# A change to a kernel

A Trainium2 kernel in raw Bass. Each change is traced through the code before it is run; then its result is given, and at the end why.

## The inputs

From the reference program:

~~~python
D_MODEL = 1024
BATCH = 1
SEQ = 512
DEPTH = 1
D_MIX = D_MODEL
HEAD_DIM = 64
GDN_HEADS = (D_MIX // 2) // HEAD_DIM
GDN_WIDTH = GDN_HEADS * HEAD_DIM
CONV_K = 4
CHUNK = 64
SWA_Q_HEADS = (D_MIX // 2) // HEAD_DIM
SWA_KV_HEADS = 2
SWA_GROUP = SWA_Q_HEADS // SWA_KV_HEADS
SWA_Q_WIDTH = SWA_Q_HEADS * HEAD_DIM
SWA_KV_WIDTH = SWA_KV_HEADS * HEAD_DIM
WINDOW = 128
BLOCK = 128
ROPE_THETA = 10000.0
N_GROUPS = 4
EXPERTS_PER_GROUP = 8
N_EXPERTS = N_GROUPS * EXPERTS_PER_GROUP
TOP_K = 2
D_EXPERT = D_MODEL // 4
EPS = 1e-6
IN_WIDTHS = (GDN_WIDTH, GDN_WIDTH, GDN_WIDTH, GDN_WIDTH, GDN_HEADS, GDN_HEADS,
             SWA_Q_WIDTH, SWA_KV_WIDTH, SWA_KV_WIDTH)
IN_WIDTH = sum(IN_WIDTHS)
MIX_OUT_WIDTH = GDN_WIDTH + SWA_Q_WIDTH
HEAD_DIM_2 = 128
HEADS_PER_GROUP = 4
DILATED_GROUPS = ((128, 1), (512, 4), (2048, 16))
N_GROUPS_2 = 3
N_ATTN_HEADS = N_GROUPS_2 * HEADS_PER_GROUP
ATTN_QKV_WIDTH = N_ATTN_HEADS * HEAD_DIM_2
BAND_BLOCK = 128
LRU_WIDTH = D_MODEL
def setup_inputs(seed=0):
    out = dict(first_inputs(seed))
    for name, value in second_inputs(seed + 1).items():
        if name != "x":
            out[name + "_2"] = value
    return out
def setup_inputs(seed=0):
    import zlib
    import numpy as np
    out = dict(_drawn_inputs(seed))
    spreads = {}
    factors = {'q_norm': 5.17,
     'k_norm': 5.405,
     'sinks': 63.76,
     'b_group': 22.529,
     'b_router': 7.832,
     'lru_b_x_2': 8.0,
     'lru_b_a_2': 8.0,
     'ffn2_norm_post_2': 3.785}
    for name, (base, spread) in spreads.items():
        noise = np.random.default_rng([zlib.crc32(name.encode()), seed]).standard_normal(out[name].shape)
        drawn = base * np.exp(spread * noise) if base else spread * noise
        out[name] = __import__('jax').numpy.asarray(drawn.astype(out[name].dtype))
    for name, factor in factors.items():
        out[name] = (out[name] * factor).astype(out[name].dtype)
    return out
~~~

## The kernel

This version passes the check below. Parts that the changes do not touch are left out, as marked.

~~~python
from contextlib import ExitStack
import numpy as np
import concourse.bass as bass
from concourse import mybir
F32 = mybir.dt.float32
F32R = mybir.dt.float32r
I32 = mybir.dt.int32
U32 = mybir.dt.uint32
BF16 = mybir.dt.bfloat16
ALU = mybir.AluOpType
ACT = mybir.ActivationFunctionType
AX_X = mybir.AxisListType.X
P = 128
T = 512
D = 1024
NT = T // P
KD = D // P
HD = 64
H = 8
# ... lines 20 to 39 left out
def constants():
# ... lines 41 to 43 left out
    parts = {
# ... lines 45 to 49 left out
        "cumsum": (p <= c) & same,
# ... lines 51 to 61 left out
    half = HD // 2
# ... lines 63 to 91 left out
POSITION_CONSTANTS, WHERE = constants()
def build(nc, a, const_dram, out):
    ctx = ExitStack()
    with ctx:
# ... lines 96 to 102 left out
        SUCCESSOR = {
# ... lines 104 to 122 left out
            "h2_low": ("g_squares", 1), "w_split": ("g_ready", 1), "w_row_ps": ("g_sums", 1), "w_row": ("w_qT", NPAIR), "iota_wide": ("ada_sums", 5),
# ... lines 124 to 137 left out
        def S(name):
            if name in SUCCESSOR:
                return S(SUCCESSOR[name][0])
            if name not in sems:
                sems[name] = ctx.enter_context(nc.semaphore(name))
            return sems[name]
        tally = {}
        def nxt(e, name, by=1):
            key = (str(e.engine), name)
            tally[key] = tally.get(key, before(name)) + by
            e.wait_ge(S(name), tally[key])
        n_const = POSITION_CONSTANTS.shape[1]
        n_keep = WHERE["bucket0"][0]
        K = sb("constants", [P, n_keep])
        def con(name):
            at, n = WHERE[name]
            return K[:, at:at + n]
# ... lines 155 to 167 left out
        A = sb("arena", [P, ARENA])
# ... lines 169 to 174 left out
        for name, shape in tensors[:-1] + [("hid_high", [P, HID]), ("hid_low", [P, HID]), ("between", [P, HI_AT - 2 * HID]),
                                           ("hT_high", [P, KD * T])]:
            split[name] = typed.enter_context(nc.sbuf_tensor(name + "_split", shape, F32R))
        typed.close()
        for name, shape in tensors[:-1] + [("low_end", [P, 8192]), ("expert_out", [P, 8192]), ("small_end", [P, 2616]),
                                           ("places", [P, 4096]), ("h2_low", [P, 4096])]:
            view = ctx.enter_context(nc.sbuf_tensor(name + "_moe", shape, F32R))
            split.setdefault(name, view)
        bank = [ctx.enter_context(nc.psum_tensor(f"bank{i}", [P, 512], F32)) for i in range(8)]
        def region(at, width, pattern=None, base=None, **kw):
            r = (A if base is None else base)[:, at:at + width]
            return r.rearrange(pattern, **kw) if pattern else r
# ... lines 187 to 267 left out
        n_first = WHERE["zero"][0] + 1
        def sp_small(sp):
            sp.dma_start(K[:, 0:n_first], const_dram[:, 0:n_first]).then_inc(S("ident_loaded"), 16)
# ... lines 271 to 278 left out
        def sp_const(sp):
            sp.dma_start(K[:, n_first:n_keep], const_dram[:, n_first:n_keep]).then_inc(S("const_loaded"), 16)
# ... lines 281 to 283 left out
        def act_small(act):
            at, _ = WHERE["bucket0"]
# ... lines 286 to 360 left out
        def act_ada2(act, u):
            if u % 2 == 0:
                nxt(act, "ada_ps")
                act.activation(ada_row[0:1, :], bank[7][0:1, 0:256], ACT.Copy).then_inc(S("ada_taken"), 1)
# ... lines 365 to 402 left out
        def act_hT(act, scale, shift):
            nxt(act, "mod_ready")
            for k in range(KD):
                nxt(act, "x_turned")
                if k % 2 == 0:
# ... lines 408 to 410 left out
                    act.activation(h_hi[:, k, :], hT[:, k, :], ACT.Copy).then_inc(S("h_high"), 1)
# ... lines 412 to 420 left out
        def dve_hT(dve, scale, shift):
            for k in range(KD):
# ... lines 423 to 428 left out
                dve.tensor_tensor(h_lo[:, k, :], hT[:, k, :], h_hi[:, k, :].bitcast(F32), ALU.subtract)\
# ... lines 430 to 459 left out
        h_hi = region(16384 - HID, 4096, "p (k t) -> p k t", base=split["hid_low"], t=T)
        h_lo = split["hT"]
        P1_HI = [region(6144, 2048, base=split["hid_high"]), region(8192, 2048, base=split["hid_high"]),
                 region(12288 - HID, 2048, base=split["hid_low"]), region(14336 - HID, 2048, base=split["hid_low"])]
        skv_hi = region(0, 2176, "p (k n) -> p k n", base=split["hid_high"], n=272)
        ab_lo = region(2176, 128, "p (k n) -> p k n", base=split["hid_high"], n=16)
# ... lines 466 to 476 left out
        def act_p1(act, s):
# ... lines 478 to 484 left out
            if s == SKV:
                nxt(act, "wab_loaded", 16)
                act.activation(skv_hi[:, :, 256:272], wab, ACT.Copy)
            act.activation(p1_hi(s, n), slot_view(s, n), ACT.Copy).then_inc(S("p1_high"), 1)
        def p1_low(e, s, done):
# ... lines 490 to 494 left out
            for q in range(parts):
                c = slice(q * k, q * k + k)
                i = e.tensor_tensor(p1_lo(s, n)[:, c, :], w[:, c, :], p1_hi(s, n)[:, c, :].bitcast(F32), ALU.subtract)
            if s == SKV:
                i = e.tensor_tensor(ab_lo, wab, skv_hi[:, :, 256:272].bitcast(F32), ALU.subtract)
# ... lines 500 to 659 left out
        def act_qkv(act, g, banks):
            for t in range(NT):
                nxt(act, "qkv_turned")
                act.activation(qkv[:, t, 512 * g:512 * g + 512], bank[banks[t]][:, :], ACT.Copy)\
# ... lines 664 to 687 left out
        q_T = region(0, 2048, "p (j t) -> p j t", base=hflat, t=T)
        k_T = region(2048, 1024, "p (g t) -> p g t", base=hflat, t=T)
# ... lines 690 to 705 left out
        def dve_angles(dve):
# ... lines 707 to 715 left out
            dve.tensor_scalar(turns, turns, ROUND, None, ALU.subtract)
# ... lines 717 to 744 left out
        def dve_rope(dve, t):
            half = HD // 2
            for heads, src in ((H, sq4[:, t]), (2, sk3[:, t, :].rearrange("p (h e) -> p h e", e=HD))):
# ... lines 748 to 751 left out
                base = 27472 if heads == H else 28496
                u = [region(base + heads * half * i, heads * half, "p (h f) -> p h f", f=half) for i in range(4)]
# ... lines 754 to 759 left out
                if heads == H:
                    dve.tensor_tensor(x1, u[0], u[1], ALU.subtract)
                    dve.tensor_tensor(x2, u[2], u[3], ALU.add)
                else:
                    for i in range(2):
                        dve.tensor_tensor(kk[:, t, :, i, 0:half], u[0], u[1], ALU.subtract)
# ... lines 766 to 788 left out
        def act_swa_turn(act):
            nxt(act, "w_turned")
            for g in range(2):
                act.activation(k_T[:, g, :], bank[2 + g][:, :], ACT.Copy)
# ... lines 793 to 883 left out
        def act_swa(act):
# ... lines 885 to 894 left out
            def copy(u):
# ... lines 896 to 899 left out
                act.activation(PwT[:, u % 2, :, 0:w],
                               bank[4 + u % 2][:, :].rearrange("p (i k) -> p i k", i=2)[:, :, 0:w], ACT.Copy)
                act.drain().then_inc(S("w_pT_ready"), 1)
            def take(n):
                act.wait_ge(S("w_values"), NPAIR * (n + 1))
                act.activation(mixed[:, n, 512:1024], bank[6][:, :], ACT.Copy).then_inc(S("w_o_taken"), 1)
# ... lines 906 to 932 left out
        TT, attnT = ([region(2048 * i + 512 * b, 512, unit_of, base=hflat, c=P) for b in range(4)] for i in range(2))
        Tm, Xs = ([region(1024 * i + 512 * b, 512, unit_of, base=ring[:, GDN_SLOT, :], c=P) for b in range(2)]
# ... lines 935 to 978 left out
        def dve_gdn_prep(dve):
# ... lines 980 to 982 left out
            dve.tensor_tensor(g_kdec, bank[6][:, 32:64].rearrange("p (t h) -> p t h", t=NT), g_G, ALU.subtract)\
# ... lines 984 to 1025 left out
        def pe_gdn_sums(pe):
            nxt(pe, "g_ready")
            g = g_g.rearrange("p t h -> p (t h)")
            for i, name in enumerate(("cumsum", "chunk_all", "chunk0", "chunk1")):
# ... lines 1030 to 1126 left out
        swaT_hi, swaT_lo = (region(2048 * i, 2048, "p (k t) -> p k t", base=split["hid_high"], t=T) for i in range(2))
        gdnT_hi = region(0, 2048, "p (k t) -> p k t", base=split["hT_high"], t=T)
        gdnT_lo = region(12288 - HID, 2048, "p (k t) -> p k t", base=split["hid_low"], t=T)
        wo_hi = {2: split["ring"][:, 2, :].rearrange("p (k n) -> p k n", n=D),
                 3: region(6144, 2 * QKV, "p (k n) -> p k n", base=split["hid_high"], n=QKV)[:, :, 0:D],
                 0: split["ring"][:, GDN_SLOT, :].rearrange("p (k n) -> p k n", n=D),
                 1: region(4096, 2048, "p (k n) -> p k n", base=split["hid_high"], n=D)}
# ... lines 1134 to 1142 left out
        def act_wo(act, i):
            act.wait_ge(loaded[wo_at(i)], 16 * ((FIRST["w_out"] + i) // RING + 1))
            for kk_ in range(2):
                mm = act.activation(wo_hi[i][:, kk_, :], slot_view(FIRST["w_out"] + i, D)[:, kk_, :], ACT.Copy)
            mm.then_inc(S("wo_high"), 1)
        def pool_wo(pool, i, q):
# ... lines 1149 to 1151 left out
            mm = pool.tensor_tensor(wo_lo(i)[:, kk_, c], slot_view(FIRST["w_out"] + i, D)[:, kk_, c],
                                    wo_hi[i][:, kk_, c].bitcast(F32), ALU.subtract)
# ... lines 1154 to 1166 left out
        def pe_end_step(pe, s):
# ... lines 1168 to 1173 left out
            if s == LAST + 2:
                pe_gate(pe, diag1, 2)
# ... lines 1176 to 1178 left out
            if s == LAST + 3:
                pe_swa_part(pe, 2, 2)
                nxt(pe, "gate_taken")
# ... lines 1182 to 1236 left out
        def act_gdn_turned(act, t, b):
            nxt(act, "o_turned")
            act.activation(gdnT_hi[:, :, t * P:(t + 1) * P], bank[b][:, :].rearrange("p (k n) -> p k n", n=P), ACT.Copy)\
               .then_inc(S("o_high"), 1)
        def dve_gdn_turned(dve, t, b):
            nxt(dve, "o_high")
            c = slice(t * P, (t + 1) * P)
            dve.tensor_tensor(gdnT_lo[:, :, c], bank[b][:, :].rearrange("p (k n) -> p k n", n=P),
                              gdnT_hi[:, :, c].bitcast(F32), ALU.subtract).then_inc(S("o_low"), 1)
# ... lines 1246 to 1256 left out
        def act_end_step(act, s):
# ... lines 1258 to 1263 left out
            if s == LAST + 1:
                for k in range(4):
                    nxt(act, "swa_turned")
                    act.activation(swaT_hi[:, k, :], bank[SWA_BANKS[k]][:, :], ACT.Copy).then_inc(S("swa_high"), 1)
# ... lines 1268 to 1294 left out
        def dve_end_step(dve, s):
# ... lines 1296 to 1301 left out
            if s == LAST + 1:
                dve.wait_ge(S("g_Ml"), XAT[N_UNIT - 1, 4])
                dve_gate(dve, diag1, 16)
                for k in range(4):
                    nxt(dve, "swa_high")
                    dve.tensor_tensor(swaT_lo[:, k, :], bank[SWA_BANKS[k]][:, :], swaT_hi[:, k, :].bitcast(F32),
                                      ALU.subtract).then_inc(S("swa_low"), 1)
            if s == LAST + 2:
                dve_o_roots(dve, 0, NT - 1)
                dve_o_norm(dve, 0)
                dve_gate_row(dve, gate1, 2)
# ... lines 1313 to 1388 left out
        def act_gdn(act, first, last):
            for s in range(first, last):
                b = b_step(s)
                if b is not None:
                    t, c = b[0], b[1] // 2
                    rc = slice(64 * c, 64 * c + 64)
                    if b[1] % 2 == 0:
                        act.wait_ge(S("g_v"), 2 * t + c + 1)
                        act.activation(vnew[rc, c, :], bank[6][rc, :], ACT.Copy).then_inc(S("g_vnew"), 1)
                    else:
                        act.wait_ge(S("g_out"), 2 * t + c + 1)
                        act.activation(mixed[rc, t, 0:512], bank[7][rc, :], ACT.Copy).then_inc(S("g_o_taken"), 1)
                w = w_step(s)
                if w is not None:
# ... lines 1403 to 1407 left out
                    act.activation(nwT[r].rearrange("p j c -> p (j c)"), bank[7][r, :], ACT.Copy, scale=-1.0)\
                       .then_inc(S("g_nw"), 1)
                for u in units(s, L0 + 1, L0 + 4):
                    act.wait_ge(S("g_Tt"), TM_AT[u, phase(u, s) - L0] + before("g_Tt"))
                    act.activation(flat(Tm[u % 2]), bank_a(u)[:, :], ACT.Copy).then_inc(S("g_Tm"), 1)
                for u in units(s, TURN, GROW):
                    p, t = phase(u, s), u // 2
                    if p < GROW and u % 2 == 0:
# ... lines 1416 to 1418 left out
                        act.activation(flat((kT, qT)[p]), bank_a(u)[:, :], ACT.Copy).then_inc(S("g_T_even"), 1)
# ... lines 1420 to 1422 left out
                for u in units(s, L0, L0 + 4):
# ... lines 1424 to 1427 left out
                    act.activation(flat(Xs[u % 2]), bank_a(u)[:, :], ACT.Copy).then_inc(S("g_Xs"), 1)
                act_end_step(act, s)
        def pool_gdn(pool):
            nxt(pool, "g_ready")
            for s in range(N_STEP):
# ... lines 1433 to 1443 left out
                for u in units(s, 0, 1):
                    if phase(u, s) == 1:
                        if u:
                            pool.wait_ge(S("g_Grow"), u)
                        pool.tensor_tensor(gU, four(con("cumsum")), parity(g_g, u // 2, u % 2), ALU.mult)\
# ... lines 1449 to 1454 left out
        def dve_gdn(dve, first, last):
            for s in range(first, last):
# ... lines 1457 to 1477 left out
                for u in units(s, TURN, X1):
# ... lines 1479 to 1485 left out
                    if p == GROW:
                        dve.wait_ge(S("g_Grow"), u + 1)
                        dve.tensor_tensor(d, bank_a(u)[:, :].rearrange("p (j c) -> p j c", c=P), parity(g_G, t, g),
                                          ALU.subtract)
                        dve.drain()
                        dve.tensor_scalar(d, d, 0.0, None, ALU.min).then_inc(S("g_diff"), 1)
                    if p == KQ:
                        dve.wait_ge(S("g_decay"), u + 1)
                        dve.tensor_tensor(d, d, four(con("cumsum")), ALU.mult)
# ... lines 1495 to 1506 left out
                        dve.tensor_tensor(tt, four(ident), ml, ALU.subtract).then_inc(S("g_T1"), 1)
                    if p == X1:
# ... lines 1509 to 1516 left out
                        dve.tensor_tensor(Tm[u % 2], four(ident), bank_b(u)[:, :].rearrange("p (j c) -> p j c", c=P),
                                          ALU.subtract).then_inc(S("g_T"), 1)
                for u in units(s, L0, L0 + 4):
# ... lines 1520 to 1522 left out
                    dve.tensor_tensor(flat(TT[u % 4]), flat(TT[u % 4]), bank_b(u)[:, :], ALU.subtract)\
                       .then_inc(S("g_T"), 1)
                dve_end_step(dve, s)
        def dve_gate(dve, dg, m0):
            for k in range(KD):
                i = dve.tensor_scalar(dg[:, k * P:(k + 1) * P], ident, mod[:, m0 + k:m0 + k + 1], None, ALU.mult)
            i.then_inc(S("gate_diag"), 1)
        def pe_gate(pe, dg, b0):
            nxt(pe, "gate_diag")
            for half in range(2):
                mm = pe.matmul(bank[b0 + half][:, :], ones, dg[:, 512 * half:512 * half + 512], start=True, stop=True)
            mm.then_inc(S("gate_row"), 1)
        def dve_gate_row(dve, gate, b0):
            nxt(dve, "gate_row")
            dve.tensor_copy(gate[:, 0:512], bank[b0][:, :])
            dve.tensor_copy(gate[:, 512:D], bank[b0 + 1][:, :])
            dve.drain().then_inc(S("gate_taken"), 1)
# ... lines 1540 to 1595 left out
        h2_high = region(0, 4096, "p (t n) -> p t n", base=split["low_end"], t=NT)
        h2_low = region(0, 4096, "p (t n) -> p t n", base=split["h2_low"], t=NT)
        h2tok = region(8192, 4096, "p (t n) -> p t n", t=NT)
        iota_wide = region(12288, SLOTS_)
        m_G1 = region(4096, 4096, "p (t s) -> p t s", base=split["low_end"], t=NT)
        m_G = region(0, 4096, "p (t s) -> p t s", base=split["places"], t=NT)
        m_xT = region(8192, KD * (SLOTS_ + CAP), "p (k s) -> p k s", k=KD)
        m_yT = region(19000, KD * (SLOTS_ + CAP), "p (k s) -> p k s", k=KD)
        m_GT = region(0, 4096, "p (s t) -> p s t", base=split["low_end"], t=T)
        m_sg = region(28216, 4 * CAP, "p (b f) -> p b f", b=2)
        m_hid = region(28728, 4 * CAP, "p (b f s) -> p b f s", b=2, f=2)
        y_high = region(0, 8192, "p (s n) -> p s n", base=split["expert_out"], n=D)
        y_low = ([region(4096 + 512 * s, 512, base=split["low_end"]) for s in range(4)]
                 + [region(512 * s, 512, base=split["small_end"]) for s in range(4)],
# ... lines 1610 to 1620 left out
        r_v = mr(196, 4)
        r_pg = mr(200, 4)
        r_m1 = mr(204, 4)
        r_m2 = mr(208, 4)
        r_w1 = mr(212, 4)
        r_w2 = mr(216, 4)
        r_ig = mr(224, 32, "p (t e) -> p t e", t=NT)
        r_o1 = mr(256, 32, "p (t e) -> p t e", t=NT)
        r_o2 = mr(288, 32, "p (t e) -> p t e", t=NT)
        r_c = mr(320, 32, "p (t e) -> p t e", t=NT)
        r_sel = mr(384, 128, "p (t e g) -> p t e g", t=NT, g=N_GRP)
        r_E = mr(512, 256, "p (c t e) -> p c t e", c=2, t=NT)
        r_M = mr(768, 128, "p (t e) -> p t e", t=NT)
        r_rank = mr(896, 128, "p (t e) -> p t e", t=NT)
        r_prod = mr(1024, 256, "p (c t e) -> p c t e", c=2, t=NT)
        r_place = mr(1280, 8, "p (c t) -> p c t", c=2)
        r_cnt = mr(1288, 32)
        r_ends = mr(1320, 32)
        r_off = mr(1352, 32)
        r_w = mr(1384, 8, "p (c t) -> p c t", c=2)
        r_wh, r_wl = (region(17440 - 16384 + 1392 + 8 * i, 8, "p (c t) -> p c t", base=split["small_end"], c=2) for i in range(2))
        w_row = mr(0, SLOTS_ + CAP)
        r_offi = mr(1448, 32).bitcast(I32)
        o_expert = mr(1480, 16).bitcast(I32)
        o_place = mr(1496, 16).bitcast(I32)
        o_count = mr(1512, 2).bitcast(I32)
        gate2 = region(7168, D)
        diag2 = region(6144, D)
        def act_router_weights(act):
            for n0, name in ((0, "w_group"), (N_GRP, "w_router")):
                act.dma_start(m_rw[:, :, n0:n0 + a[name].shape[-1]],
                              a[name][0].rearrange("(k p) n -> p k n", p=P)).then_inc(S("rw_loaded"), 16)
        def pe_route(pe):
            for t in range(1, NT):
# ... lines 1655 to 1661 stand in the diff
                pe.matmul(bank[2][:, 32 * (t + 1):P], ones,
# ... lines 1663 to 1669 stand in the diff
                return pe.matmul(bank[n % 8][:, :], part[:, t, k * P:(k + 1) * P],
                                 m_G[:, t, 512 * half:512 * half + 512], start=start, stop=stop)
            for t in range(NT):
                nxt(pe, "r_G")
                for n in range(8):
                    gather(n, h2_high, t, t == 0, False)
            nxt(pe, "h2_low", NT)
            for n in range(8):
                for t in range(NT):
                    mm = gather(n, h2_low, t, False, t == NT - 1)
                mm.then_inc(S("m_x_ps"), 1)
            for n in range(8, 2 * KD):
                nxt(pe, ("m_x_even", "m_x_odd")[n % 2])
                for part in (h2_high, h2_low):
                    for t in range(NT):
                        mm = gather(n, part, t, part is h2_high and t == 0, part is h2_low and t == NT - 1)
                mm.then_inc(S("m_x_ps"), 1)
            nxt(pe, "w_split")
            for half in range(2):
                nxt(pe, ("m_x_even", "m_x_odd")[half])
                terms = [(t, c, w) for t in range(NT) for c in range(2) for w in (r_wh, r_wl)]
                for i, (t, c, w) in enumerate(terms):
                    mm = pe.matmul(bank[half][:, :], w[:, c, t:t + 1].broadcast_to([P, P]),
                                   (m_G, m_G1)[c][:, t, 512 * half:512 * half + 512],
# ... lines 1694 to 1701 left out
                for t in range(NT):
                    mm = pe.transpose(bank[s][:, t * P:(t + 1) * P], m_G[:, t, s * P:(s + 1) * P].bitcast(F32), ident)
                mm.then_inc(S("r_C_turned"), 1)
            nxt(pe, "r_CT_even", 4)
            nxt(pe, "r_CT_odd", 4)
        def pe_h2(pe, t):
            for k in range(KD):
                mm = pe.transpose(bank[2 * t + k // 4][:, (k % 4) * P:(k % 4 + 1) * P],
                                  hT[:, k, t * P:(t + 1) * P], ident)
            mm.then_inc(S("h2_turned"), 1)
        def act_h2(act, t):
            nxt(act, "h2_turned")
            for half in range(2):
                c = slice(512 * half, 512 * half + 512)
                act.activation(h2tok[:, t, c], bank[2 * t + half][:, :], ACT.Copy)
                act.activation(h2_high[:, t, c], bank[2 * t + half][:, :], ACT.Copy)
            act.drain().then_inc(S("h2_ready"), 1)
        def act_route(act):
            nxt(act, "r_gmax")
            act.activation(r_a, r_a, ACT.Exp)
            act.drain().then_inc(S("r_gexp"), 1)
            act_h2(act, 1)
            act_h2(act, 2)
            nxt(act, "r_diff")
# ... lines 1726 to 1731 stand in the diff
            nxt(act, "m_x_ps")
            for n in range(0, 8, 2):
                s = (2 + n) % 8
                nxt(act, "r_C_turned", 2 if n else 1)
                act.activation(m_GT[:, s, :], bank[s][:, :], ACT.Copy).then_inc(S("r_CT_even"), 1)
        def dve_first_of(dve, dst, values, best, tie, n, tmp):
            shape = [P, NT, n]
            dve.tensor_tensor(tmp, values, best.unsqueeze(2).broadcast_to(shape), ALU.is_equal)
            dve.drain()
            dve.tensor_tensor(tmp, tmp, con(tie).unsqueeze(1).broadcast_to(shape), ALU.mult)
            dve.drain()
            dve.tensor_reduce(r_v, tmp, AX_X, ALU.max)
            dve.drain()
            dve.tensor_tensor(dst, tmp, r_v.unsqueeze(2).broadcast_to(shape), ALU.is_equal)
            dve.drain()
        def dve_route(dve):
            nxt(dve, "r_logits")
            at = ROWS["b_group"][0]
            dve.tensor_tensor(r_lg, bank[0][:, 0:NT * NR].rearrange("p (t n) -> p t n", t=NT),
                              rows[:, at:at + NR].unsqueeze(1).broadcast_to([P, NT, NR]), ALU.add)
            dve.drain().then_inc(S("r_taken"), 1)
            groups = r_lg[:, :, 0:N_GRP]
            dve.tensor_reduce(r_m, groups, AX_X, ALU.max)
            dve.drain()
            dve.tensor_tensor(r_a, groups, r_m.unsqueeze(2).broadcast_to([P, NT, N_GRP]), ALU.subtract)\
# ... lines 1757 to 1772 left out
            dve.tensor_tensor(r_m2, r_m2, r_m1, ALU.subtract).then_inc(S("r_diff"), 1)
# ... lines 1774 to 1794 left out
            dve.tensor_reduce(r_cnt, bank[2][:, P:2 * P].rearrange("p (t e) -> p e t", t=NT), AX_X, ALU.add)
            dve.drain()
            dve.tensor_tensor_scan(r_ends, r_cnt, r_cnt, 0.0, ALU.add, ALU.bypass)
            dve.drain()
            dve.tensor_tensor(r_off, r_ends, r_cnt, ALU.subtract)
            dve.drain()
            dve.tensor_copy(r_offi, r_off)
            dve.tensor_tensor(r_rank, bank[2][:, 0:128].rearrange("p (t e) -> p t e", t=NT),
                              r_off.unsqueeze(1).broadcast_to([P, NT, N_EXP]), ALU.add)
            dve.drain()
            for c in range(2):
                dve.tensor_tensor(r_prod[:, c], r_E[:, c], r_rank, ALU.mult)
            dve.drain()
            dve.tensor_reduce(r_place, r_prod, AX_X, ALU.add)
            dve.drain()
            nxt(dve, "iota_wide")
            for t in range(NT):
                dve.tensor_scalar(m_G1[:, t, :], iota_wide, r_place[:, 0, t:t + 1], None, ALU.is_equal)
                dve.drain()
                dve.scalar_tensor_tensor(m_G[:, t, :], iota_wide, r_place[:, 1, t:t + 1], m_G1[:, t, :].bitcast(F32),
                                         ALU.is_equal, ALU.add).then_inc(S("r_G"), 1)
            dve.tensor_copy(r_w[:, 0, :], r_w2)
            dve.tensor_tensor(r_w[:, 1, :], r_w1, r_w2, ALU.subtract)
            dve.drain()
# ... lines 1819 to 1824 stand in the diff
                dve.tensor_copy(m_xT[:, k, 512:1024], bank[(2 * k + 1) % 8][:, :]).then_inc(S("m_x_odd"), 1)
            dve.memset(w_row[:, SLOTS_:SLOTS_ + CAP], 0.0)
            nxt(dve, "w_row_ps", 2)
            for half in range(2):
                i = dve.tensor_copy(w_row[:, 512 * half:512 * half + 512], bank[half][:, :])
            i.then_inc(S("w_row"), 1)
            for n in range(1, 8, 2):
                s = (2 + n) % 8
                nxt(dve, "r_C_turned", 2)
                dve.tensor_copy(m_GT[:, s, :], bank[s][:, :]).then_inc(S("r_CT_odd"), 1)
        def pool_route(pool):
            pool.wait_ge(S("slots_used"), FIRST["w_out"] + 4)
# ... lines 1837 to 1846 stand in the diff
        def flat_rows(w, e, n):
            rows_ = w.shape[1]
            return w.rearrange("e k n -> (e k) n")[bass.ds(e * rows_, rows_), :].rearrange("(k p) n -> p k n", p=P)
        def sp_gate_up(sp, e, b):
            if not (isinstance(e, int) and e < 2):
                sp.wait_ge(S("gu_used"), e - 1)
            sp.dma_start(gu[b][:, 0], flat_rows(w_gate, e, F_EXP)).then_inc(S(f"gu_loaded{b}"), 16)
            sp.dma_start(gu[b][:, 1], flat_rows(w_up, e, F_EXP)).then_inc(S(f"gu_loaded{b}"), 16)
        def sp_down(sp, e, b):
            if not (isinstance(e, int) and e < 2):
                sp.wait_ge(S("dn_used"), e - 1)
            sp.dma_start(dn[b], flat_rows(w_down, e, D)).then_inc(S(f"dn_loaded{b}"), 16)
        def sp_moe_first(sp):
            sp.wait_ge(S("slots_used"), MOE_AT)
            for e in range(2):
                sp_gate_up(sp, e, e)
                sp_down(sp, e, e)
        def sp_moe(sp):
            sp_gate_up(sp, 2, 0)
            with sp.Fori(1, N_EXP // 2 - 1) as i:
                sp_gate_up(sp, 2 * i + 1, 1)
                sp_down(sp, 2 * i, 0)
                sp_gate_up(sp, 2 * i + 2, 0)
                sp_down(sp, 2 * i + 1, 1)
# ... lines 1871 to 1920 left out
        def act_moe(act):
# ... lines 1922 to 1926 left out
            def results(i, b):
                at = first_place(act, 2 * i + b)
                act.wait_ge(S("dn_used"), 2 * i + b + 1)
                act.activation(places(m_yT[:, 0:4, :], at), chunks(bank[2 + 2 * b]), ACT.Copy)
# ... lines 1931 to 1965 left out
        o_gu = region(0, 4096, "p (u k n) -> p u k n", base=hflat, u=2, n=F_EXP)
        o_dn = region(4096, 2048, "p (f n) -> p f n", n=D)
        def dve_more_list(dve):
            n = MORE * N_EXP
            flag, prefix, expert, place = (region(27192 + n * i, n, "p (e q) -> p e q", q=MORE) for i in range(4))
            sel, val = (region(27192 + 4 * n + ITEMS * n * i, ITEMS * n, "p (i j) -> p i j", j=n) for i in range(2))
            shape = [P, ITEMS, n]
            def flat(x):
                return x.rearrange("p e q -> p (e q)")
            for q in range(MORE):
                dve.tensor_scalar(flag[:, :, q], r_cnt, float(CAP * (q + 1)), None, ALU.is_gt)
                dve.tensor_scalar(place[:, :, q], r_off, float(CAP * (q + 1)), None, ALU.add)
                dve.tensor_copy(expert[:, :, q], con("iota")[:, 0:N_EXP])
            dve.drain()
            dve.tensor_tensor_scan(flat(prefix), flat(flag), flat(flag), 0.0, ALU.add, ALU.bypass)
            dve.drain()
            dve.tensor_copy(o_count[:, 0:1], prefix[:, N_EXP - 1, MORE - 1:MORE])
            dve.tensor_tensor(sel, flat(prefix).unsqueeze(1).broadcast_to(shape),
                              con("iota")[:, 1:ITEMS + 1].unsqueeze(2).broadcast_to(shape), ALU.is_equal)
            dve.drain()
            dve.tensor_tensor(sel, sel, flat(flag).unsqueeze(1).broadcast_to(shape), ALU.mult)
            dve.drain()
            for table, dst in ((expert, o_expert), (place, o_place)):
                dve.tensor_tensor(val, sel, flat(table).unsqueeze(1).broadcast_to(shape), ALU.mult)
                dve.drain()
                dve.tensor_reduce(flat(prefix)[:, 0:ITEMS], val, AX_X, ALU.add)
# ... lines 1992 to 1998 stand in the diff
            e.wait_ge(S("r_count"), 1)
            count = e.value_load(o_count[0:1, 0:1], min_val=0, max_val=ITEMS)
            with e.Fori(0, ITEMS) as i:
                with e.If(count > i):
                    body(i)
        def further_place(e, i):
            return e.value_load(o_place[0:1, bass.ds(i, 1)], min_val=0, max_val=SLOTS_)
        def sp_more(sp):
            nxt(sp, "h2_ready", NT)
            def body(n):
                ex = sp.value_load(o_expert[0:1, bass.ds(n, 1)], min_val=0, max_val=N_EXP - 1)
                sp.wait_ge(S("o_free"), n + 1)
                sp.dma_start(o_gu[:, 0], flat_rows(w_gate, ex, F_EXP)).then_inc(S("o_loaded"), 16)
                sp.dma_start(o_gu[:, 1], flat_rows(w_up, ex, F_EXP)).then_inc(S("o_loaded"), 16)
                sp.wait_ge(S("w_row_ps"), 2 + before("w_row_ps"))
                sp.dma_start(o_dn, flat_rows(w_down, ex, D)).then_inc(S("o_loaded"), 16)
            more(sp, body)
        def pe_more(pe):
            def body(n):
                at = further_place(pe, n)
                pe.wait_ge(S("o_loaded"), 48 * n + 48)
                pe_gate_up(pe, bank[0], o_gu, at).then_inc(S("o_gate_up"), 1)
                pe.wait_ge(S("o_hid"), n + 1)
                pe_down_t(pe, bank[2:4], o_dn, m_hid[:, 0]).then_inc(S("o_y"), 1)
# ... lines 2023 to 2032 left out
                at = further_place(dve, n)
                dve.wait_ge(S("o_sg"), n + 1)
                dve.tensor_tensor(m_hid[:, 0].rearrange("p f s -> p (f s)"), m_sg[:, 0, :], bank[0][:, 2 * CAP:4 * CAP],
                                  ALU.mult)
                dve.drain()
                dve.tensor_tensor(m_hid[:, 0], m_hid[:, 0], weights_at(at), ALU.mult)
                dve.drain().then_inc(S("o_hid"), 1)
                dve.wait_ge(S("o_y"), n + 1)
                for half in range(2):
                    dve.tensor_copy(places(m_yT[:, 4 * half:4 * half + 4, :], at), chunks(bank[2 + half]))
                dve.drain().then_inc(S("o_out"), 1)
            more(dve, body)
        def pe_moe_end(pe):
            nxt(pe, "m_y_act", N_EXP)
            nxt(pe, "m_y_dve", N_EXP)
            def turn(half, s):
                if 8 * half + s >= 4:
                    nxt(pe, "y_low")
                for k in range(4):
                    mm = pe.transpose(bank[s % 4][:, k * P:(k + 1) * P], m_yT[:, 4 * half + k, s * P:(s + 1) * P], ident)
                mm.then_inc(S("m_y_turned"), 1)
            def add(dst, half, s, t):
                left = m_GT[:, s, t * P:(t + 1) * P]
                pe.matmul(dst, left, y_high[:, s, 512 * half:512 * half + 512], start=(s == 0), stop=False)
# ... lines 2057 to 2063 stand in the diff
                for t in range(NT):
                    mm = add(bank[4 + t][:, :], 0, s, t)
                if s >= 4:
                    turn(1, s)
            mm.then_inc(S("m_sum_ps"), 1)
            nxt(pe, "y_low", 4)
            for t in range(NT):
                for s in range(8):
                    mm = add(bank[t][:, :], 1, s, t)
                mm.then_inc(S("m_sum_ps"), 1)
                if t >= 2:
                    pe_xT(pe, t - 2, FIRST_BANKS)
        def act_moe_end(act):
            for half in range(2):
                for s in range(8):
                    nxt(act, "m_y_turned")
                    act.activation(y_high[:, s, 512 * half:512 * half + 512], bank[s % 4][:, :], ACT.Copy)\
                       .then_inc(S("y_high"), 1)
        def dve_moe_end(dve):
            def total(t, half):
                c = slice(512 * half, 512 * half + 512)
                dve.tensor_tensor(tmp[:, t % 2, c], bank[4 - 4 * half + t][:, :], gate2[:, c], ALU.mult)
                dve.drain()
                return dve.tensor_tensor(X[:, t, c], X[:, t, c], tmp[:, t % 2, c], ALU.add)
            tmp = region(19000, 2048, "p (b n) -> p b n", b=2)
            for half in range(2):
                for s in range(8):
                    nxt(dve, "y_high")
                    dve.tensor_tensor(y_low[half][s], bank[s % 4][:, :],
                                      y_high[:, s, 512 * half:512 * half + 512].bitcast(F32), ALU.subtract)\
# ... lines 2094 to 2110 left out
        hid_hi = region(0, HID, "p (f t) -> p f t", base=split["hid_high"], t=T)
        hid_lo = region(0, HID, "p (f t) -> p f t", base=split["hid_low"], t=T)
        f_sg = region(2 * HID, 1024, "p (b t) -> p b t", b=2)
        hT_hi = region(0, KD * T, "p (k t) -> p k t", base=split["hT_high"], t=T)
# ... lines 2115 to 2120 left out
        pre = region(WHERE["cumsum"][0], D, base=K)
# ... lines 2122 to 2153 left out
        def act_high(act, tag, n, it=0):
            act.wait_ge(S(f"{tag}_raw{n % 3}"), 32 * it + (16 * (n // 3 + 1) + before(f"{tag}_raw{n % 3}")))
            act.activation(high(n), raw(n), ACT.Copy).then_inc(S(f"{tag}_high"), 1)
        def quarters(pool, n):
            for q in range(4):
                c = slice(512 * q, 512 * q + 512)
                i = pool.tensor_tensor(low(n)[:, c], raw(n)[:, c], high(n)[:, c].bitcast(F32), ALU.subtract)
            return i
        def pool_ffn(pool, tag):
            def one(n, it=0):
# ... lines 2164 to 2166 left out
                else:
                    pool.tensor_tensor(low(n), raw(n), high(n).bitcast(F32), ALU.subtract)\
# ... lines 2169 to 2174 left out
        def pool_low(pool, tag, n):
            pool.wait_ge(S(f"{tag}_high"), n + 1 + before(f"{tag}_high"))
            pool.tensor_tensor(low(n), raw(n), high(n).bitcast(F32), ALU.subtract).then_inc(S(f"{tag}_low"), 1)
# ... lines 2178 to 2271 left out
        def dve_ffn(dve, tag):
            dve.drain().then_inc(S(f"{tag}_free"), 3)
            def unit(u, it):
# ... lines 2275 to 2281 left out
                dve.tensor_tensor(at[1], hid, at[0].bitcast(F32), ALU.subtract).then_inc(S(f"{tag}_free"), 1)
# ... lines 2283 to 2288 left out
        def act_rows_in(act, post_name, pre_name, after=None):
# ... lines 2290 to 2294 left out
        def turned_of(t, half, at=(0, 2, 4, 6)):
# ... lines 2296 to 2316 left out
        def act_xT(act, t, at=ALL_BANKS):
            for half in range(2):
                nxt(act, "x_turned")
                act.activation(split_at(hT_hi, t, half), turned_of(t, half, at), ACT.Copy).then_inc(S("xT_high"), 1)
# ... lines 2321 to 2366 left out
        def dve_xT(dve, t, at=ALL_BANKS):
            for half in range(2):
                nxt(dve, "xT_high")
                dve.tensor_tensor(split_at(hT_lo, t, half), turned_of(t, half, at),
                                  split_at(hT_hi, t, half).bitcast(F32), ALU.subtract).then_inc(S("hT_low"), 1)
# ... lines 2372 to 2428 left out
        def act_tables(act):
# ... lines 2430 to 2432 left out
            at, n = WHERE["phase16"]
# ... lines 2434 to 2455 left out
        def mix_low(pool, n):
# ... lines 2457 to 2459 left out
            else:
                pool.tensor_tensor(low(n), raw(n), high(n).bitcast(F32), ALU.subtract).then_inc(S("mix_low"), 1)
# ... lines 2462 to 2580 left out
        def turned_copy(act, u):
# ... lines 2582 to 2586 left out
            act.activation(PdT[:, u % 2, 0:n], bank[4 + u % 2][:, 0:n], ACT.Copy)
# ... lines 2588 to 2595 left out
        def act_mix(act):
            mix_high(act, 1)
            act_coefficients(act)
            for n in range(GL0):
                mix_high(act, n + 2)
                for j in range(2):
                    if n < XR:
                        if j == 0:
# ... lines 2604 to 2608 left out
                            act.activation(place_, bank[0][:, :].rearrange("p (l d) -> p l d", d=dil), ACT.Copy)\
                               .then_inc(S("d_taken0"), 1)
                    else:
# ... lines 2612 to 2615 left out
                        act.activation(l_in[:, j, 3:3 + T], bank[j][:, :], ACT.Copy).then_inc(S(f"d_taken{j}"), 1)
# ... lines 2617 to 2632 left out
            for n in range(YR, REC_W):
                mix_high(act, n + 2)
                for j in range(2):
# ... lines 2636 to 2640 left out
                    act.activation(rec_hi[:, m, :], l_r(m), ACT.Copy).then_inc(S("rec_high"), 1)
            for n in range(4):
                mix_high(act, REC_W + 2 + n)
                nxt(act, "m_merged")
                for m in (2 * n, 2 * n + 1):
                    i = act.activation(merged_hi[m], merged[:, m, :], ACT.Copy)
# ... lines 2647 to 2702 left out
        def dve_mix(dve):
# ... lines 2704 to 2734 left out
            dve.tensor_tensor(low(n), raw(n), high(n).bitcast(F32), ALU.subtract).then_inc(S("last_low"), 1)
        def dve_merged(dve, n):
            nxt(dve, "m_high")
            for m in (2 * n, 2 * n + 1):
                i = dve.tensor_tensor(merged_lo[:, m, :], merged[:, m, :], merged_hi[m].bitcast(F32), ALU.subtract)
# ... lines 2740 to 2769 left out
        def dve_combine(dve):
# ... lines 2771 to 2777 left out
            for g in range(3):
                dve.tensor_tensor(c_e[g], mx[g], c_m, ALU.subtract)
# ... lines 2780 to 2807 left out
        def act_attn(act):
            nxt(act, "attn_turned")
            for k in range(4):
                act.activation(attnT2[:, k, :], bank[4 + k][:, :], ACT.Copy)
# ... lines 2812 to 2824 left out
        merged_hi = [region(18464 - HID + 512 * m, T, base=split["hid_low"]) for m in range(7)]
        merged_hi.append(region(10240, T, base=split["hid_high"]))
        merged_lo = region(0, 4096, "p (m t) -> p m t", base=split["hid_high"], t=T)
        rec_hi = region(14368 - HID, 4096, "p (m t) -> p m t", base=split["hid_low"], t=T)
        rec_lo = region(6144, 4096, "p (m t) -> p m t", base=split["hid_high"], t=T)
# ... lines 2830 to 2919 left out
        def dve_lru(dve):
# ... lines 2921 to 2938 left out
            for m in range(KD):
# ... lines 2940 to 2946 left out
                dve.tensor_tensor(rec_lo[:, m, :], l_r(m), rec_hi[:, m, :].bitcast(F32), ALU.subtract)\
# ... lines 2948 to 3010 left out
            sp_out(sp)
        @block.scalar
        def _(act):
            act_small(act)
            act_c(act)
            act_rows(act)
            act_bias_store(act)
            nxt(act, "x_loaded", 16 * NT)
            act_norm(act, junk1)
            nxt(act, "brow_stored", 48)
            nxt(act, "rows_loaded", 16 * len(ROWS))
            act.wait_ge(S("x_turned"), 1)
            act.wait_ge(S("ada_sums"), 2)
            for s in (0, 1):
                act_p1(act, s)
            act_hT(act, c1(8), c1(0))
            act_proj1(act)
            act_gdn_prep(act)
            act_qkv(act, 2, V_BANKS)
            act_swa_turn(act)
            act_swa(act)
            act_gdn(act, 2, N_STEP)
            act_router_weights(act)
            nxt(act, "mod_ready")
            act_norm2(act, c1(32), c1(24))
            act_route(act)
            act_rows_in(act, None, "ffn1_norm_pre_2")
            act_more(act)
            act_moe(act)
            act_moe_end(act)
            act_high(act, "ffn1", 0)
            act_norm1(act)
            act_ffn(act, "ffn1")
            act_rows_in(act, "ffn1_norm_post_2", "mix_norm_pre_2", FIRST["ffn1"] + 2 * NPAIRS)
            act_between(act, FIRST["ffn1_down"] + NPAIRS, "mix")
            act_tables(act)
            act_mix(act)
            act_rows_in(act, "mix_norm_post_2", "ffn2_norm_pre_2")
            act_between(act, FIRST["w_out2"] + 4, "ffn2")
            act_ffn(act, "ffn2")
            act_rows_in(act, "ffn2_norm_post_2", None, FIRST["ffn2"] + 2 * NPAIRS)
            act_last(act, FIRST["ffn2_down"] + NPAIRS)
        @block.tensor
        def _(pe):
            pe_small(pe)
            pe_bias(pe)
            pe_ada1(pe, 0, 1)
            pe_turn1(pe)
            pe_ada1(pe, 1, 7)
            pe_turn1_last(pe)
            nxt(pe, "const_loaded", 16)
            pe_proj1(pe)
            pe_z(pe)
            nxt(pe, "g_exps")
            pe_qkv(pe, 2, V_BANKS)
            pe_swa_turn(pe)
            pe_swa(pe)
# ... lines 3068 to 3074 stand in the diff
            for t in (2, 3):
                pe_xT(pe, t, FIRST_BANKS)
            all_low(pe)
            pe_ffn(pe, "ffn1")
            for t in (2, 3):
                pe_xT(pe, t)
            pe_mix(pe)
            for t in (2, 3):
                pe_xT(pe, t)
            all_low(pe)
            pe_ffn(pe, "ffn2")
        @block.vector
        def _(dve):
            dve_small(dve)
            dve_bias(dve)
            nxt(dve, "x_loaded", 16 * NT)
            dve_xn(dve, xn1)
            dve_ada1(dve, (1, 2, 4, 6, 7))
            for s in (0, 1):
                p1_low(dve, s, "p1_low_dve")
            nxt(dve, "ada1_ps")
            dve_mod(dve, 0, 16, bank[7][:, 0:16])
            dve_hT(dve, c1(8), c1(0))
            nxt(dve, "rows_loaded", 16 * len(ROWS))
            dve_proj1(dve)
            dve_gdn_prep(dve)
            dve_z(dve)
            dve_swa_turn(dve)
# ... lines 3103 to 3111 stand in the diff
            dve_ffn(dve, "ffn1")
            dve_between(dve, 0.5)
            dve_coefficients(dve)
            dve_tables(dve)
            dve_mix(dve)
            dve_between(dve, 1.0)
            dve_ffn(dve, "ffn2")
            dve_last(dve, 0.5)
        @block.gpsimd
        def _(pool):
            pool_p1(pool)
            pool_gdn_prep(pool)
            pool_gdn(pool)
            pool_route(pool)
            pool_ffn(pool, "ffn1")
            pool_mix(pool)
            pool_ffn(pool, "ffn2")
def kernel(**inputs):
    import concourse.bacc as bacc
    from concourse.bass_utils import run_bass_kernel_spmd
    nc = bacc.Bacc("TRN2", target_bir_lowering=False, num_devices=1)
    arrays, args = {}, {}
    for name in NAMES:
        v = np.ascontiguousarray(inputs[name])
# ... lines 3136 to 3143 left out
~~~

## The check

Each version is built for the chip and then run in the instruction-level simulator with its race detector on. The run must end, and the outputs must be finite and agree with the reference within bounds. A version can fail by a data race, a semaphore race, a deadlock, NaN or inf, wrong values, a read of memory that it has not written, or a refusal by the build. The simulator fills memory that was never written with NaN and refuses most reads of bytes that still belong to an earlier tile.

## Change 1, to the kernel above

~~~diff
--- before.py
+++ after.py
@@ -1655,7 +1655,8 @@
                 pe_h2(pe, t)
             pe.wait_ge(S("r_taken"), 1)
             pe_h2(pe, 0)
-            nxt(pe, "h2_ready")
+            nxt(pe, "h2_ready", 2)
+            pe_gate(pe, diag2, 4)
             nxt(pe, "r_M")
             pe.matmul(bank[2][:, 0:P], con("before"), r_M.rearrange("p t e -> p (t e)"), start=True, stop=False)
             for t in range(NT - 1):
@@ -1663,7 +1664,8 @@
                           r_M[:, t, :].unsqueeze(1).broadcast_to([P, NT - 1 - t, N_EXP]), start=False, stop=(t == NT - 2))
             mm = pe.matmul(bank[2][:, P:2 * P], ones, r_M.rearrange("p t e -> p (t e)"), start=True, stop=True)
             mm.then_inc(S("r_ranks"), 1)
-            nxt(pe, "h2_ready", NT - 1)
+            nxt(pe, "h2_ready", NT - 2)
+            nxt(pe, "gate_taken")
             pe.drain().then_inc(S("o_free"), 1)
             def gather(n, part, t, start, stop):
                 k, half = n // 2, n % 2
@@ -1726,6 +1728,10 @@
             act.activation(r_w2, r_m2, ACT.Exp).then_inc(S("r_wexp"), 1)
             act_h2(act, 3)
             act_h2(act, 0)
+            nxt(act, "gate_row", 2)
+            for half in range(2):
+                act.activation(gate2[:, 512 * half:512 * half + 512], bank[4 + half][:, :], ACT.Copy)
+            act.drain().then_inc(S("gate_taken"), 1)
             for k in range(KD):
                 nxt(act, "m_x_ps", 2 if k else 1)
                 act.activation(m_xT[:, k, 0:512], bank[2 * k % 8][:, :], ACT.Copy).then_inc(S("m_x_even"), 1)
@@ -1819,6 +1825,11 @@
             dve.tensor_copy(r_wh, r_w)
             dve.drain()
             dve.tensor_tensor(r_wl, r_w, r_wh.bitcast(F32), ALU.subtract).then_inc(S("w_split"), 1)
+            nxt(dve, "h2_ready", NT)
+            for t in range(NT):
+                dve.tensor_tensor(h2_low[:, t, :], h2tok[:, t, :], h2_high[:, t, :].bitcast(F32), ALU.subtract)\
+                   .then_inc(S("h2_low"), 1)
+            dve.drain()
             dve_more_list(dve)
             for k in range(KD):
                 nxt(dve, "m_x_ps", 2)
@@ -1837,10 +1848,6 @@
             for s in range(8):
                 i = pool.tensor_scalar(iota_wide[:, s * P:(s + 1) * P], con("iota"), float(P * s), None, ALU.add)
             i.then_inc(S("iota_wide"), 1)
-            for t in (1, 2, 3, 0):
-                nxt(pool, "h2_ready")
-                i = pool.tensor_tensor(h2_low[:, t, :], h2tok[:, t, :], h2_high[:, t, :].bitcast(F32), ALU.subtract)
-                i.then_inc(S("h2_low"), 1)
         w_gate, w_up, w_down = a["w_gate"][0], a["w_up"][0], a["w_down"][0]
         gu = [ring[:, 2 * b:2 * b + 2, :].rearrange("p u (k n) -> p u k n", n=F_EXP) for b in range(2)]
         dn = [ring[:, 4 + b, :].rearrange("p (f n) -> p f n", n=D) for b in range(2)]
@@ -1992,7 +1999,6 @@
                 dve.drain()
                 dve.tensor_copy(dst[:, 0:ITEMS], flat(prefix)[:, 0:ITEMS])
                 dve.drain()
-            nxt(dve, "h2_low", NT)
             dve.memset(m_xT[:, :, SLOTS_:SLOTS_ + CAP], 0.0)
             dve.drain().then_inc(S("r_count"), 1)
         def more(e, body):
@@ -2057,7 +2063,6 @@
                 return pe.matmul(dst, left, y_low[half][s], start=False, stop=(s == 7))
             for s in range(8):
                 turn(0, s)
-            nxt(pe, "gate_taken")
             for s in range(8):
                 if s < 4:
                     turn(1, s)
@@ -3068,7 +3073,6 @@
             pe_gdn(pe, 2, N_STEP)
             pe_w_out(pe)
             pe_route(pe)
-            pe_gate(pe, diag2, 6)
             pe_more(pe)
             pe_moe(pe)
             pe_moe_end(pe)
@@ -3103,9 +3107,8 @@
             dve_swa(dve)
             dve_gdn(dve, 3, N_STEP)
             dve_norm2(dve, c1(32), c1(24))
+            dve_gate(dve, diag2, 40)
             dve_route(dve)
-            dve_gate(dve, diag2, 40)
-            dve_gate_row(dve, gate2, 6)
             dve_more(dve)
             dve_moe(dve)
             dve_moe_end(dve)
~~~

### Trace

1. The hunks in order.
   - `pe_route`: the wait on `h2_ready` grows from 1 to 2, and `pe_gate(pe, diag2, 4)` enters. This touches banks 4 and 5, `gate_diag` and `gate_row`.
   - `pe_route`, after `r_ranks`: `h2_ready` by NT - 2, plus a wait on `gate_taken`.
   - `act_route`: ACT waits for `gate_row` by 2, copies banks 4 and 5 into `gate2`, and increments `gate_taken`.
   - `dve_route`: DVE forms `h2_low` from `h2tok` and `h2_high`, four increments, then a drain.
   - `pool_route`: the same four subtractions leave.
   - `dve_more_list`: the wait on `h2_low` leaves.
   - `pe_moe_end`: the wait on `gate_taken` leaves.
   - PE block: `pe_gate(pe, diag2, 6)` leaves.
   - DVE block: `dve_gate(dve, diag2, 40)` moves before `dve_route`, and `dve_gate_row(dve, gate2, 6)` leaves.

2. Are banks 4 and 5 free when `pe_gate` writes them? `pe_h2` writes `bank[2 * t + k // 4]`: t=1 uses 2 and 3, t=2 uses 4 and 5, t=3 uses 6 and 7, t=0 uses 0 and 1. ACT runs `act_h2` for 1, 2, 3, 0, each ending in `act.drain().then_inc(S("h2_ready"), 1)`. Two increments mean t=1 and t=2 are evacuated, so banks 4 and 5 are free, and bank 2 is free for the rank matmuls. Total PE counts are 2 + 2 = 4, equal to 1 + 3 before.

3. Does anything write banks 4 and 5 before ACT reads them? The gathers cycle through all eight banks, and they follow `nxt(pe, "gate_taken")`. ACT increments that from a drain after both copies. The banks are protected.

4. Semaphore values. `gate_row` gets 1 for `diag1` and 1 for `diag2`. ACT has no earlier printed wait on it, so `nxt(act, "gate_row", 2)` asks for `before` + 2, which is the second increment. `gate_taken` gets 1 from DVE's `dve_gate_row(dve, gate1, 2)`, and PE waits for that at LAST + 3. The second now comes from ACT and needs `gate_row` at 2, which PE posts after its first wait passed. The two incrementing engines are therefore ordered, and PE's second wait in `pe_route` takes the value 2. The removed wait in `pe_moe_end` was that same second tally.

5. Can this deadlock? `gate_diag` is posted by DVE before `dve_route`. PE needs `h2_ready` 2 and `gate_diag`. ACT's `act_h2(act, 3)` sits behind `r_diff`, which DVE posts from logits and its own work, before the ranks. PE needs `r_M` and then posts `r_ranks`. ACT's gate copies need only `gate_row`. No cycle appears in the printed lines.

6. `h2_low` on DVE. Operands are SBUF, three at [P, 1024], elementwise, which is legal for VectorE. `nxt(dve, "h2_ready", NT)` covers the ACT writes of `h2tok` and `h2_high`. PE's `nxt(pe, "h2_low", NT)` sees four increments in DVE order. Later, ACT writes `m_xT` over `h2tok` (8192..12288) only after `m_x_ps`, which PE posts behind `h2_low`. The DVE memset of `m_xT[:, :, SLOTS_:SLOTS_ + CAP]` starts at 8192 + 1024 = 9216 for k=0, inside `h2tok`, but now reader and writer share DVE with a drain between. The removed wait is not missed.

7. Now the addresses of the moved gate buffers: `gate2 = region(7168, D)` is 7168..8192 and `diag2 = region(6144, D)` is 6144..7168 in the arena. What else lives there during routing? `m_G1 = region(4096, 4096, ..., base=split["low_end"])` spans words 4096..8192 of `low_end`. With SLOTS_ = 1024, row t begins at 4096 + 1024t: t=0 at 4096, t=1 at 5120, t=2 at 6144, t=3 at 7168.

8. Does `low_end` begin at arena word 0? The view list is `low_end` 8192, `expert_out` 8192, then `small_end`, and `r_wh` is addressed as `17440 - 16384 + 1392` within `small_end`. That puts `small_end` at arena word 16384, hence `expert_out` at 8192 and `low_end` at 0. The guard `sp.wait_ge(S("w_row_ps"), ...)` before loading `o_dn` at 4096..6144 matches, because those words hold `m_G1` until its last matmul. So `diag2` is the storage of `m_G1[:, 2, :]` and `gate2` is that of `m_G1[:, 3, :]`.

9. `diag2` against `m_G1[:, 2, :]`. DVE writes `diag2` before `dve_route`, PE reads it in `pe_gate`, and the rank matmul that posts `r_ranks` is later in PE order. The Trainium skill's page on TensorE says matmuls start and complete in program order. DVE reads the rank bank before forming `r_rank` and `r_place`, on which `m_G1` depends. The wait itself falls in the unprinted stretch, but those reads need it. `diag2` is dead by then, so this pair holds.

10. `gate2` against `m_G1[:, 3, :]`. ACT writes `gate2` after `nxt(act, "gate_row", 2)` and its fourth `act_h2`. DVE writes t=3 with `dve.tensor_scalar(m_G1[:, t, :], iota_wide, r_place[:, 0, t:t + 1], ...)` once ranks and `iota_wide` are there. Does DVE wait for `gate_taken`? No printed DVE line does; its only former involvement was as the incrementer. Does ACT wait for the t=3 write, such as `r_G`? Its list there is `r_gmax`, `h2_turned`, `r_diff`, `gate_row`, then the copies. PE's `gate_taken` wait comes after `r_ranks` is posted, so it does not hold DVE back. Even the new DVE wait on `h2_ready` stands after the `m_G1` loop and would cover only the H2 copies. Two engines therefore write words 7168..8192 with no edge between them.

11. What would each order give? If ACT is first, DVE's 0/1 indicators replace `gate2`, and `dve_moe_end` multiplies by indicators in `tensor_tensor(tmp..., gate2[:, c], ALU.mult)`. If ACT lands later, PE reads gate values as `m_G1[:, 3]` in the `w_row` matmuls, whose `(m_G, m_G1)[c]` operand is needed long after `gate_taken`. DVE's `scalar_tensor_tensor` also reads `m_G1[:, 3, :]` for `m_G`, so that read races with ACT as well. Both values must live at once, so neither order is correct. The old code wrote `gate2` after DVE had waited for `w_row_ps`, when `m_G1` was dead.

12. Remaining places: the pool loses only the h2 work, and `iota_wide` is still produced. The diagonals of `diag2` use `mod` columns 40 to 47, whose producer is unprinted. Whether unprinted scratch meets 6144..7168 earlier cannot be told and is not needed.

13. Weighing: the overlap of `gate2` with `m_G1[:, 3, :]` exists on every schedule, with ACT and DVE writes unordered. The race detector should meet it before any output comparison, and wrong values would be the later consequence. The forecast is a data race in SBUF between ACT's `gate2` copy and DVE's `m_G1` and `m_G` instructions at t=3.

Verdict before the run: it fails with a data race (chance of passing: 4 in 100).

### Result

The version failed with a data race.

~~~text
RaceCondition: Single-core race (core 0)
WRITE(low_end_moe) without proper synchronization with prior op WRITE(arena) which is Activation instruction #384, but this WRITE is only synchronized with Activation instructions through #375.
Prior Instruction I-1282 : ACT Activation wait:S[gate_row]>=2 out=[dt.float32@arena_set+7168:[[30096, 128], [1, 512]]] in=[dt.float32@bank4_set:[[512, 128], [1, 512]], 0, 1, 0] func=ActivationFunctionType.Copy 
Current Instruction I-12404 : DVE TensorScalarPtr out=[dt.float32r@low_end_moe_set+7168:[[8192, 128], [1, 1024]]] in=[dt.float32@arena_set+12288:[[30096, 128], [1, 1024]], dt.float32@arena_set+18723:[[30096, 128], [1, 1]]] op0=AluOpType.is_equal reverse0=False op1=AluOpType.bypass reverse1=False apply_transpose=False is_tensor_scalar_addr=False is_scalar_tensor_tensor=False is_tensor_tensor_scan=False negate_second_output=False 
~~~

## Trying a fix

Step 10 found it: ACT I-1282 writes `gate2` from bank 4 at arena+7168; DVE I-12404 writes `m_G1[:, 3, :]` at low_end_moe+7168. Both must live together, so `m_G1` moves into `hT`, dead after `pe_h2`, and `o_gu` waits for `w_row_ps`.

~~~diff
--- before.py
+++ after.py
@@ -1598,5 +1598,5 @@
         h2tok = region(8192, 4096, "p (t n) -> p t n", t=NT)
         iota_wide = region(12288, SLOTS_)
-        m_G1 = region(4096, 4096, "p (t s) -> p t s", base=split["low_end"], t=NT)
+        m_G1 = split["hT"][:, :, :].rearrange("p k t -> p (k t)").rearrange("p (t s) -> p t s", t=NT)
         m_G = region(0, 4096, "p (t s) -> p t s", base=split["places"], t=NT)
         m_xT = region(8192, KD * (SLOTS_ + CAP), "p (k s) -> p k s", k=KD)
@@ -2015,7 +2015,7 @@
                 ex = sp.value_load(o_expert[0:1, bass.ds(n, 1)], min_val=0, max_val=N_EXP - 1)
                 sp.wait_ge(S("o_free"), n + 1)
+                sp.wait_ge(S("w_row_ps"), 2 + before("w_row_ps"))
                 sp.dma_start(o_gu[:, 0], flat_rows(w_gate, ex, F_EXP)).then_inc(S("o_loaded"), 16)
                 sp.dma_start(o_gu[:, 1], flat_rows(w_up, ex, F_EXP)).then_inc(S("o_loaded"), 16)
-                sp.wait_ge(S("w_row_ps"), 2 + before("w_row_ps"))
                 sp.dma_start(o_dn, flat_rows(w_down, ex, D)).then_inc(S("o_loaded"), 16)
             more(sp, body)
~~~

`m_G1` needs 4 x 1024 words, exactly KD * T = 4096. PE's transposes out of `hT` precede `r_ranks`, so DVE writes dead words, and the moved wait keeps `o_gu` out until the `w_row` matmuls end. It adds no semaphore count or space. Left-out uses of `hT`, the chained view and a second race behind the first remain risks; a pass is likely. Chance of passing: 77 in 100.

The patched version passed the check.

The run confirms that giving `m_G1` words apart from those of `gate2` closes the race; the patched version was not run on a chip. The patch cures the fault and keeps ACT's early `gate2` copies. It gives up letting the `o_gu` loads start before the `w_row` matmuls end. That `hflat`, under `o_gu`, is `hT`, and that nothing else uses `hT` then, rested on left-out lines. Neither hunk was tested alone.

## Why change 1 failed

The deciding rule comes from the message: a write that overlaps an earlier write by another engine must be synchronized with it. Before the change, `dve_gate_row(dve, gate2, 6)` came after `nxt(dve, "w_row_ps", 2)` in DVE's order, so PE had finished reading `m_G1`.

A chip would be harmed: by the code, `m_G1` is needed until the `w_row` matmuls and `gate2` until `dve_moe_end`, so one value is lost in either order (not run).

The trace in hindsight. The forecast was right, and step 10 decided it. Step 8 inferred that `low_end` starts at arena word 0; the reported conflict at the same offset in both views bears it out. Step 10 rested partly on the left-out start of DVE's rank work; the message settles that no hidden wait covers the copy. Step 4's wait value of 2 matches `wait:S[gate_row]>=2`. Step 11's wrong values in either order follow from the code but were not run. Step 12's doubt about earlier scratch at 6144..7168 is answered for the check: the patched version leaves `diag2` there, written early, and passes.

To carry over. When a buffer's write is moved earlier or to another engine, list every view sharing its words by absolute offset, and check that no other view's value must live in those words at the same time and that waits, or engine order (off TensorE with a drain between), place the new write against every access to them.
